# A change to a kernel

A Trainium2 kernel in raw Bass. Each change is traced through the code before it is run; then its result is given, and at the end why.

## The inputs

From the reference program:

~~~python
D_MODEL = 1024
BATCH = 1
SEQ = 1024
DEPTH = 1
ATTN_HEADS = 16
ATTN_KV_HEADS = 4
ATTN_HEAD_DIM = 64
ATTN_GROUPS = ATTN_HEADS // ATTN_KV_HEADS
ATTN_WIDTH = ATTN_HEADS * ATTN_HEAD_DIM
ATTN_KV_WIDTH = ATTN_KV_HEADS * ATTN_HEAD_DIM
WINDOW = 128
ATTN_BLOCK = 128
MLSTM_HEADS = 8
MLSTM_QK_DIM = 64
MLSTM_V_DIM = 128
MLSTM_QK_WIDTH = MLSTM_HEADS * MLSTM_QK_DIM
MLSTM_V_WIDTH = MLSTM_HEADS * MLSTM_V_DIM
MLSTM_CHUNK = 64
CONV_WIDTH = 4
FORGET_BIAS_LO = 3.0
FORGET_BIAS_HI = 6.0
M_INIT = -1e30
RMS_EPS = 1e-6
SPLIT_SIZES = (ATTN_WIDTH, ATTN_KV_WIDTH, ATTN_KV_WIDTH, ATTN_WIDTH,
               MLSTM_QK_WIDTH, MLSTM_QK_WIDTH, MLSTM_V_WIDTH, MLSTM_HEADS, MLSTM_HEADS,
               MLSTM_V_WIDTH, MLSTM_V_WIDTH, D_MODEL, D_MODEL)
SPLIT_IDX = tuple(sum(SPLIT_SIZES[:i + 1]) for i in range(len(SPLIT_SIZES) - 1))
PROJ_WIDTH = sum(SPLIT_SIZES)
F_GATE_OFFSET = sum(SPLIT_SIZES[:8])
kernel_name = 'hybrid_swa_sink_mlstm_gated_merge'
def setup_inputs(seed: int = 0) -> dict:
    key = jax.random.key(seed)
    ks = jax.random.split(key, 12)
    nrm = jax.random.normal
    x = nrm(ks[0], (BATCH, SEQ, D_MODEL), jnp.float32)
    norm_w = 1.0 + 0.02 * nrm(ks[1], (DEPTH, D_MODEL), jnp.float32)
    w_in = nrm(ks[2], (DEPTH, D_MODEL, PROJ_WIDTH), jnp.float32) * (D_MODEL ** -0.5)
    b_in = 0.01 * nrm(ks[3], (DEPTH, PROJ_WIDTH), jnp.float32)
    b_in = b_in.at[:, F_GATE_OFFSET:F_GATE_OFFSET + MLSTM_HEADS].add(
        jnp.linspace(FORGET_BIAS_LO, FORGET_BIAS_HI, MLSTM_HEADS, dtype=jnp.float32))
    attn_sinks = 0.5 * nrm(ks[4], (DEPTH, ATTN_HEADS), jnp.float32)
    conv_w = nrm(ks[5], (DEPTH, CONV_WIDTH, 2 * MLSTM_QK_WIDTH), jnp.float32) * (CONV_WIDTH ** -0.5)
    conv_b = 0.01 * nrm(ks[6], (DEPTH, 2 * MLSTM_QK_WIDTH), jnp.float32)
    mlstm_norm_w = 1.0 + 0.02 * nrm(ks[7], (DEPTH, MLSTM_V_WIDTH), jnp.float32)
    w_branch_attn = nrm(ks[8], (DEPTH, ATTN_WIDTH, D_MODEL), jnp.float32) * (ATTN_WIDTH ** -0.5)
    w_branch_mlstm = nrm(ks[9], (DEPTH, MLSTM_V_WIDTH, D_MODEL), jnp.float32) * (MLSTM_V_WIDTH ** -0.5)
    w_out = nrm(ks[10], (DEPTH, D_MODEL, D_MODEL), jnp.float32) * (D_MODEL ** -0.5)
    final_norm_w = 1.0 + 0.02 * nrm(ks[11], (D_MODEL,), jnp.float32)
    return {'x': x, 'norm_w': norm_w, 'w_in': w_in, 'b_in': b_in, 'attn_sinks': attn_sinks,
            'conv_w': conv_w, 'conv_b': conv_b, 'mlstm_norm_w': mlstm_norm_w,
            'w_branch_attn': w_branch_attn, 'w_branch_mlstm': w_branch_mlstm,
            'w_out': w_out, 'final_norm_w': final_norm_w}
def setup_inputs(seed=0):
    import zlib
    import numpy as np
    out = dict(_drawn_inputs(seed))
    spreads = {}
    factors = {'norm_w': 6.757,
     'attn_sinks': 200.0,
     'conv_b': 64.0,
     'mlstm_norm_w': 110.849,
     'final_norm_w': 22.621}
    for name, (base, spread) in spreads.items():
        noise = np.random.default_rng([zlib.crc32(name.encode()), seed]).standard_normal(out[name].shape)
        drawn = base * np.exp(spread * noise) if base else spread * noise
        out[name] = __import__('jax').numpy.asarray(drawn.astype(out[name].dtype))
    for name, factor in factors.items():
        out[name] = (out[name] * factor).astype(out[name].dtype)
    return out
~~~

## The kernel

This version passes the check below. Parts that the changes do not touch are left out, as marked.

~~~python
import concourse.bass as bass
from concourse import mybir
from contextlib import ExitStack
F32 = mybir.dt.float32
F32R = mybir.dt.float32r
BF16 = mybir.dt.bfloat16
I8 = mybir.dt.int8
ALU = mybir.AluOpType
ACT = mybir.ActivationFunctionType
AXX = mybir.AxisListType.X
ds = bass.ds
P = 128
D = 1024
T = 1024
KT = D // P
NB = T // P
HEADS, KV, HD = 16, 4, 64
GR = HEADS // KV
MH, MK, MV = 8, 64, 128
PAIRS = MH // 2
EPS = 1e-6
NEG = -1e30
BANK = 512
KB = 1024
# ... lines 25 to 27 left out
R_NORM, R_MNORM, R_CONVW, R_CONVB, ROWS = 68, 76, 84, 116, 124
STD_TILES, BA, BM, BO = 5, 5, 13, 21
GATES = 1
TERMS = 3
MMS = 2 * KT * TERMS
KH = KT // 2
PRODUCT = KH * TERMS
PAIR = 7 * PRODUCT
WPAIRS = 32
OPAIRS = NB // 2
# ... lines 38 to 48 left out
def later(i):
# ... lines 50 to 66 left out
def build(nc, x, norm_w, w_in, b_in, sinks, conv_w, conv_b, mnorm_w, wba, wbm, w_out, fnorm_w, out):
    ctx = ExitStack()
    with ctx:
        def sem(name):
            return ctx.enter_context(nc.semaphore(name))
        BASE = 16512
        H_AT = BASE
        W_AT = H_AT + 112 * KB
        EV_AT = W_AT + 34 * KB
        M_AT = EV_AT + 8 * KB
        kept = [M_AT + 43744]
        def at(name, offset, shape, dt=F32):
            return nc.alloc_sbuf_tensor_at(name, shape, dt, offset=offset)
# ... lines 80 to 100 left out
        o11, o_s2, o12, o22, o_s3, o_s1, o_s4 = [h_block(name, n) for n, name in
                                                  enumerate(("o11", "o_s2", "o12", "o22", "o_s3", "o_s1", "o_s4"))]
        def h_full(name, n, part):
            return at(name, H_AT + 16 * KB * n + 8 * KB * part, [P, KH, BANK])
# ... lines 105 to 111 stand in the diff
        w22 = at("w22", W_AT + 6 * KB, [P, KH, P])
        t1 = at("t1", W_AT + 8 * KB, [P, KH, P])
        t2 = at("t2", W_AT + 10 * KB, [P, KH, P])
# ... lines 115 to 119 left out
        ring0, ring1 = ring(0, 26), ring(1, 30)
        w_raw = [at(f"w_raw{s}", W_AT + 4 * KB * s, [P, KT, P]) for s in range(2)]
        w_hi = [at(f"w_hi{s}", W_AT + o * KB, [P, KT, P], F32R) for s, o in enumerate((16, 8, 24))]
# ... lines 123 to 132 stand in the diff
        g_f = at("g_f", M_AT + 4096, [MH, T])
        f12 = at("f12", M_AT + 8224, [P, KH, BANK])
        s4_sum = at("s4_sum", M_AT + 20512, [P, KH, BANK])
# ... lines 136 to 173 left out
        merged = at("merged", M_AT, [P, KT, T])
        o_t2 = at("o_t2", M_AT + 32768, [P, KH, P])
        x_more = at("x_more", M_AT + 35488, [P, 2, T])
# ... lines 177 to 190 left out
        sumsq = sb("sumsq", [P, 2 * NB])
# ... lines 192 to 202 left out
        pair_decay = sb("pair_decay", [P, NB])
        pair_norm = sb("pair_norm", [P, 2])
        den = sb("den", [P, 2])
# ... lines 206 to 211 stand in the diff
        FRESH = 6
        X = [4, 5, 6, 7]
        O_BANKS = [(4, 5, 6, 7), (2, 3, 0, 1)]
# ... lines 215 to 219 left out
        scr_if = nc.dram_tensor("gates_scratch", [2, MH, T], F32).ap()
        scr_end = nc.dram_tensor("ends_scratch", [2, MH * NB, 1], F32).ap()
        scr_before = nc.dram_tensor("before_scratch", [MH, NB], F32).ap()
# ... lines 223 to 229 stand in the diff
        vectors_in = sem("vectors_in")
        x_in = [sem(f"x_in{t}") for t in range(NB)]
        gate_slot_clear = sem("gate_slot_clear")
        w_in_sem = [sem(f"w_landed{s}") for s in range(2)]
        w_split = sem("w_split")
        tile_done = sem("tile_done")
# ... lines 236 to 269 left out
        sum_made = sem("sum_made")
        w1_hi = sem("w1_hi")
        w2_hi = sem("w2_hi")
        w3_hi = sem("w3_hi")
        w4_hi = sem("w4_hi")
        w5_hi = sem("w5_hi")
        w6_hi = sem("w6_hi")
        w7_hi = sem("w7_hi")
        w1_ready = sem("w1_ready")
        w2_ready = sem("w2_ready")
        w3_ready = sem("w3_ready")
        w4_ready = sem("w4_ready")
        w5_ready = sem("w5_ready")
        w6_ready = sem("w6_ready")
        w7_ready = sem("w7_ready")
        p1_done = sem("p1_done")
        p2_done = sem("p2_done")
        p3_done = sem("p3_done")
        p4_done = sem("p4_done")
        p5_done = sem("p5_done")
        p6_done = sem("p6_done")
        p7_done = sem("p7_done")
        a_copied = sem("a_copied")
        b_out = sem("b_out")
        c_out = sem("c_out")
        c11_out = sem("c11_out")
        c12_out = sem("c12_out")
        c21_out = sem("c21_out")
        c22_out = sem("c22_out")
# ... lines 299 to 352 left out
        wo_sum = sem("wo_sum")
        wo_stored = sem("wo_stored")
        um_free = sem("um_free")
        wo_again = [sem(f"wo_again{n}") for n in range(3)]
        wo_hi_ready = sem("wo_hi_ready")
        wo_split = sem("wo_split")
        merged_ready = sem("merged_ready")
        merged_rest = sem("merged_rest")
        res_sumsq = sem("res_sumsq")
        res_var = sem("res_var")
        res_root = sem("res_root")
        y_ready = sem("y_ready")
        y_out = [sem(f"y_out{s}") for s in range(2)]
        passed = sem("passed")
        sp_passed = sem("sp_passed")
# ... lines 368 to 375 stand in the diff
            return q_T[:, j, token_half(h)]
        def z_dest(j, h):
# ... lines 378 to 383 stand in the diff
            return mz[:, j, token_half(h)]
        def ua_part(k):
# ... lines 386 to 397 left out
        block = ctx.enter_context(nc.Block())
# ... lines 399 to 401 left out
        x_rows = x.rearrange("(t p) d -> p t d", p=P)
        wo_rows = w_out.rearrange("(k p) n -> p k n", p=P)
        out_rows = out.rearrange("(t p) d -> p t d", p=P)
        @block.sync
        def _(sp):
            for t in range(4):
                sp.dma_start(xs[:, t, :], x_rows[:, t, :]).then_inc(x_in[t], 16)
            for row, src in ((R_Q, b_in[0:MI0]), (R_O, b_in[MO0:GM0 + D]), (R_NORM, norm_w),
                             (R_MNORM, mnorm_w), (R_CONVB, conv_b)):
                rows = src.shape[0] // P
# ... lines 412 to 520 left out
            sp.wait_ge(p3_done, WPAIRS)
            u_block(2, scr_m, UM_f[:, 2, 1], um_in)
            def weights(t0, tiles):
                cols = [c if isinstance(c, int) else sp.snap(c) for _, _, c in tiles]
                need = [n if isinstance(n, int) else sp.snap(n) for n in (t0 + j - 1 for j, _, _ in tiles)]
                for (j, src, _), c, n in zip(tiles, cols, need):
                    sp.wait_ge(w_split, n)
                    sp.sem_inc(sp_passed, 1)
                    s = slot(BA + j)
                    sp.dma_start(w_raw[s][:], src[:, :, ds(c, P)]).then_inc(w_in_sem[s], 16)
# ... lines 531 to 533 left out
            def output_weights():
                sp.wait_ge(tile_done, BM)
# ... lines 536 to 574 stand in the diff
            sp.wait_ge(v_out, 16 * 2)
            sp.wait_ge(ga_out, 16 * KV)
            sp.wait_ge(gm_out, 16 * PAIRS)
        @block.gpsimd
        def _(pool):
# ... lines 580 to 664 left out
            for j in range(2):
                s = slot(BA + j)
                pool.wait_ge(first_w_hi, j + 1)
                if j == 0:
                    pool.wait_ge(p2_done, WPAIRS)
                if j == 1:
                    pool.wait_ge(ua_ready, KT)
                nc.gpsimd.tensor_tensor(flat(w_lo[s][:]), flat(w_raw[s][:]), flat(w_hi[s][:]).bitcast(F32), ALU.subtract)\
                    .then_inc(w_split, 1)
            def split_tiles(i):
                for j in range(2):
                    s, t = slot(BA + j), BA + 2 * i + j
                    pool.wait_ge(w_in_sem[s], landed(BA + j) + 16 * i)
                    pool.wait_ge(tile_done, t - 1)
                    split(flat(w_raw[s][:]), flat(w_hi[s][:]), flat(w_lo[s][:]))
            with pool.Fori(1, KT) as i:
# ... lines 681 to 717 stand in the diff
            def dense(t, s, lo, hi, gate=None, halves=False):
                for m in range(lo, hi):
# ... lines 720 to 730 left out
                if hi == MMS:
                    mm.then_inc(tile_done, 1)
# ... lines 733 to 786 left out
            def turn_attention_v(n):
                pe.wait_ge(tile_out, 4 + n)
                for c in range(NB):
                    mm = nc.tensor.transpose(ps[:, X[2 * n + c // 4], (c % 4) * P:(c % 4 + 1) * P],
                                             ev[:, n, c * P:(c + 1) * P], ident[:])
# ... lines 792 to 799 stand in the diff
                    mm = nc.tensor.matmul(ps[:, bank, :], w[:, k, :], h[:, k, :], start=(m == 0), stop=(m == PRODUCT - 1))
                return mm
            def product_1(i, lo, hi):
                if lo == 0:
                    pe.wait_ge(w1_ready, i + 1)
                    until(pe, c21_out, i)
                mm = terms(BANK_A, ring0, h11, lo, hi)
                if hi == PRODUCT:
                    mm.then_inc(p1_done, 1)
            def product_6(i, lo, hi):
                if lo == 0:
                    pe.wait_ge(w6_ready, i + 1)
# ... lines 812 to 1005 left out
            def branch_a_step(i):
                if not later(i):
                    pe.wait_ge(c22_out, WPAIRS)
                branch(BA + 2 * i, 1, ua_part, None if later(i) else ua_landed)
                if not later(i):
                    pe.wait_ge(c12_out, WPAIRS)
# ... lines 1012 to 1015 left out
                branch(BM + 1 + 2 * i, 0, um_part, None, final(i, KT // 2))
            ended(pe, KT // 2, branch_m_step)
# ... lines 1018 to 1062 stand in the diff
        @block.scalar
        def _(act):
            A = nc.scalar.activation
            def squares_of(t):
                act.wait_ge(x_in[t], 16)
                act.drain()
                A(ev[:, 0, :], xs[:, t, :], ACT.Square, accum_out=sumsq[:, t:t + 1]).then_inc(x_sumsq, 1)
# ... lines 1070 to 1072 left out
            def high_parts(half):
                for k in range(KT):
                    act.wait_ge(x_turned, KT * half + k + 1)
                    A(H[half][k // KH][0][:, k % KH, :], ps[:, BANKS[half][k], :], ACT.Copy,
                      scale=par[:, R_NORM + k:R_NORM + k + 1]).then_inc(hT_hi_ready, 1)
# ... lines 1078 to 1303 left out
            def mlstm_step(p):
# ... lines 1305 to 1409 left out
                def sum_squares(c):
                    act.drain()
                    act.wait_ge(m_den, 8 * p + c + 1)
                    for j in range(2):
                        if j:
                            act.drain()
                        ins = A(junk[:], v1[:, c, j, 0:MV], ACT.Square, scale=den_inv[:, c, j:j + 1],
                                accum_out=sumsq[:, 2 * c + j:2 * c + j + 1])
                    return ins
                for c in range(NB):
# ... lines 1420 to 1426 left out
                    if c:
                        act.wait_ge(m_state, 8 * p + c)
                        for j in range(2):
                            ins = A(inter[:, j, :], ps[:, X[3], j * (MV + 1):(j + 1) * (MV + 1)], ACT.Copy,
                                    scale=tok_gate[:, c, 1, j:j + 1])
# ... lines 1432 to 1460 left out
            def gate_tanh_of(j, n):
                act.wait_ge(gate_in[j], 16 * n)
                A(ev[:, j, :], ev[:, j, :], ACT.Tanh, scale=0.5).then_inc(gate_tanh, 1)
            act.wait_ge(gm_out, 16 * PAIRS)
            def branch_a_step(i):
# ... lines 1466 to 1472 left out
                if not final(i, KT // 2):
                    for j in range(2):
                        A(UM[:, ds(i, 1), 0, j, :], UM_f[:, ds(i, 1), 1, j, :], ACT.Copy).then_inc(um_hi, 1)
                else:
                    act.wait_ge(mu_ready, PAIRS)
# ... lines 1478 to 1488 stand in the diff
                    act.wait_ge(tile_out, BM - 1 + n)
                else:
                    act.wait_ge(merged_ready, n - 1)
# ... lines 1492 to 1588 stand in the diff
            def variance(t):
                dve.wait_ge(x_sumsq, t + 1)
                V.tensor_scalar(rstd[:, t:t + 1], sumsq[:, t:t + 1], 1.0 / D, EPS, ALU.mult, ALU.add).then_inc(x_var, 1)
# ... lines 1592 to 1594 left out
            def normalised(t):
                inverse_root(t)
                dve.drain()
                V.tensor_scalar(xs[:, t, :], xs[:, t, :], rstd[:, t:t + 1], None, ALU.mult).then_inc(x_norm, 1)
            def low_parts(half):
                for k in range(KT):
                    hi, lo = H[half][k // KH]
                    dve.wait_ge(hT_hi_ready, KT * half + k + 1)
# ... lines 1603 to 1984 left out
            def branch_a_step(i):
                for j in range(2):
# ... lines 1987 to 1993 left out
                    V.tensor_tensor(lo, full, hi.bitcast(F32), ALU.subtract).then_inc(um_ready, 1)
                    dve.wait_ge(gate_tanh, n + 1)
                    dve.wait_ge(tile_done, BA + 1 + n)
# ... lines 1997 to 2005 stand in the diff
                if n == 2:
                    dve.wait_ge(wo_in, 16 * 4)
                    V.tensor_tensor(f_s1[:], f_o21[:], f_o22[:], ALU.add).then_inc(wo_sum, 1)
# ... lines 2009 to 2024 stand in the diff
                    ins = V.scalar_tensor_tensor(ev[:, j, part], ev[:, j, part], 1.0, dense_ps(BM + j)[:, part],
                                                 ALU.add, ALU.mult)
# ... lines 2027 to 2030 left out
                if last:
                    gated(slice(0, 2 * P)).then_inc(merged_ready, 1)
                else:
# ... lines 2034 to 2058 stand in the diff
                V.tensor_tensor(r, sumsq[:, 2 * j:2 * j + 1], sumsq[:, 2 * j + 1:2 * j + 2], ALU.add)
                dve.drain()
                V.tensor_scalar(r, r, 1.0 / D, EPS, ALU.mult, ALU.add).then_inc(res_var, 1)
# ... lines 2062 to 2122 stand in the diff
    import concourse.bacc as bacc
    from concourse.bass_utils import run_bass_kernel_spmd
    ins = {"x": x[0], "norm_w": norm_w[0], "w_in": w_in[0], "b_in": b_in[0], "attn_sinks": attn_sinks[0],
# ... lines 2126 to 2138 left out
~~~

## The check

Each version is built for the chip and then run in the instruction-level simulator with its race detector on. The run must end, and the outputs must be finite and agree with the reference within bounds. A version can fail by a data race, a semaphore race, a deadlock, NaN or inf, wrong values, a read of memory that it has not written, or a refusal by the build. The simulator fills memory that was never written with NaN and refuses most reads of bytes that still belong to an earlier tile. The race detector takes semaphore waits and drains, with what follows from them, as order. Queue order serves between TensorE's matmuls and transposes, except in the row-tile case below; on another engine it does not order a compute instruction's write after an earlier compute instruction's read, whatever the distance. It also counts as data races, when nothing orders them, two engines on one PSUM bank and 32-partition quadrant, reads included; two matmuls from different row tiles of one tiling mode into one bank and quadrant; and two Pool instructions in which different Q7 cores both read or both write the same 16 partitions, the cores being counted from each operand's start partition. A wait on an engine's compute instruction covers its earlier compute instructions. Most reads of SBUF or PSUM bytes last written under another tensor's name are refused, padding included.

## Change 1, to the kernel above

~~~diff
--- before.py
+++ after.py
@@ -105,7 +105,9 @@
         f_o11, f_o12, f_o22 = h_full("f_o11", 0, 1), h_full("f_o12", 2, 1), h_full("f_o22", 3, 1)
         f_o21, f_s1, f_s3 = h_full("f_o21", 1, 1), h_full("f_s1", 1, 0), h_full("f_s3", 1, 1)
         f_s2, f_s4 = h_full("f_s2", 1, 1), h_full("f_s4", 1, 0)
-        f_again = [h_full(f"f_again{n}", n, 1) for n in (4, 5, 6)]
+        s3_hi = at("s3_hi", H_AT + 32 * KB, [P, KH, BANK], F32R)
+        s3_lo = at("s3_lo", H_AT + 24 * KB, [P, KH, BANK], F32R)
+        f_again = [h_full(f"f_again{n}", n, 1) for n in (5, 6)]
         w11 = at("w11", W_AT, [P, KH, P])
         w21 = at("w21", W_AT + 2 * KB, [P, KH, P])
         w12 = at("w12", W_AT + 4 * KB, [P, KH, P])
@@ -123,10 +125,12 @@
         w_lo = [at(f"w_lo{s}", W_AT + (o + 4) * KB, [P, KT, P], F32R) for s, o in enumerate((16, 8, 24))]
         um_hi67 = at("um_hi67", W_AT + 26 * KB, [P, 2, T], F32R)
         o_ring = [(at(f"o_ring{n}_hi", W_AT + o * KB, [P, KH, P], F32R),
-                   at(f"o_ring{n}_lo", W_AT + (o + 2) * KB, [P, KH, P], F32R)) for n, o in enumerate((8, 12, 16, 20, 26))]
+                   at(f"o_ring{n}_lo", W_AT + (o + 2) * KB, [P, KH, P], F32R)) for n, o in enumerate((8, 12, 4, 26, 30))]
         o_t1 = at("o_t1", W_AT + 24 * KB, [P, KH, P])
-        o_t3 = at("o_t3", W_AT + 30 * KB, [P, KH, P])
-        o_t4 = at("o_t4", W_AT + 32 * KB, [P, KH, P])
+        o_t3 = at("o_t3", W_AT, [P, KH, P])
+        o_t4 = at("o_t4", W_AT + 2 * KB, [P, KH, P])
+        fnw = at("fnw", W_AT + 16 * KB, [P, T])
+        squares = at("squares", W_AT + 20 * KB, [P, BANK])
         ev = at("ev", EV_AT, [P, 2, T])
         xs = at("xs", M_AT, [P, NB, T])
         g_i = at("g_i", M_AT, [MH, T])
@@ -206,6 +210,7 @@
         den_inv = sb("den_inv", [P, NB, 2])
         gate_T = sb("gate_T", [P, 4, MH, NB])
         c_in_order = at("c_in_order", kept[0], [P, T])
+        x_early = at("x_early", kept[0], [P, T])
         c_split = sb("c_split", [P, T], F32R)
         ps = ctx.enter_context(nc.psum_tensor("ps", [P, 8, BANK], F32))
         BANKS = [[0, 2, 4, 5, 6, 7, 1, 3], [4, 5, 1, 3, 6, 7, 4, 5]]
@@ -223,7 +228,8 @@
         scr_decay = nc.dram_tensor("decay_scratch", [MH * NB, 1], F32).ap()
         scr_u = nc.dram_tensor("u_scratch", [KT, P, T], F32).ap()
         scr_m = nc.dram_tensor("m_scratch", [KT, P, T], F32).ap()
-        scr_s = nc.dram_tensor("s_scratch", [3, P, KH, BANK], F32).ap()
+        scr_s = nc.dram_tensor("s_scratch", [2, P, KH, BANK], F32).ap()
+        scr_split = nc.dram_tensor("s_split_scratch", [2, P, KH, BANK], F32).ap()
         scr_a = nc.dram_tensor("ga_scratch", [KT, P, T], F32).ap()
         scr_g = nc.dram_tensor("gm_scratch", [KT, P, T], F32).ap()
         params_in = sem("params_in")
@@ -368,8 +374,6 @@
         def merged_part(half, o, j):
             n = 2 * o + j
             return merged[:, KH * half:KH * half + KH, n * P:(n + 1) * P]
-        fnw = w_raw[0][:].rearrange("p k n -> p (k n)")
-        squares = w_raw[1][:].rearrange("p k n -> p (k n)")
         def token_half(h):
             return slice(h * BANK, (h + 1) * BANK)
         def q_part(j, h):
@@ -378,6 +382,19 @@
             return silu_z[:, j, token_half(h)]
         def ev_part(j, h):
             return ev[:, j, token_half(h)]
+        def y_part(o, j, h, half=True):
+            part = slice(2 * h, 2 * h + 2) if half else slice(0, 4)
+            if o == 0:
+                return ev[:, j, :].rearrange("p (a n) -> p a n", a=4)[:, part, :]
+            return merged[:, 4 * j + part.start:4 * j + part.stop, 2 * P * (o - 1):2 * P * o]
+        def x_part(o, j, h):
+            rows = x_more[:, j, :] if o else x_early[:] if j else ev[:, 0, :]
+            return rows.rearrange("p (a n) -> p a n", a=4)[:, 2 * h:2 * h + 2, :]
+        def out_part(t, h, half):
+            rows = out_rows[:, t, :].rearrange("p (a n) -> p a n", a=4)
+            return rows[:, 2 * h:2 * h + 2, :] if half else rows
+        def o_bank(bank):
+            return ps[:, bank, :].rearrange("p (a n) -> p a n", a=2)
         def raw_part(j, h):
             return raw[:, j, 3 + h * BANK:3 + (h + 1) * BANK]
         def mz_dest(j, h):
@@ -536,39 +553,46 @@
                 for half, dst in ((0, f_o11), (0, f_o21), (1, f_o22), (1, f_o12)):
                     first = BANK if dst in (f_o21, f_o22) else 0
                     sp.dma_start(dst[:], wo_rows[:, KH * half:KH * half + KH, first:first + BANK]).then_inc(wo_in, 16)
-            def keep_sum(n, made, f):
-                sp.wait_ge(wo_sum, made)
-                sp.dma_start(scr_s[n], f[:]).then_inc(wo_stored, 16)
             for i in range(KT // 2):
                 weights(BM + 2 * i, [(0, wbm_cols, 2 * P * i), (1, wbm_cols, P + 2 * P * i)])
                 if i == 0:
                     output_weights()
-                if i == 1:
-                    keep_sum(1, 1, f_s1)
-                    keep_sum(0, 2, f_s3)
                 if i == 2:
-                    keep_sum(2, 4, f_s4)
-            sp.wait_ge(w_split, BO)
-            sp.dma_start(fnw, fnorm_w.partition_broadcast(P)).then_inc(vectors_in, 16)
-            sp.wait_ge(wo_stored, 16 * 3)
-            for n in range(3):
-                sp.wait_ge(um_free, n + 1)
-                sp.dma_start(f_again[n][:], scr_s[n]).then_inc(wo_again[n], 16)
+                    sp.wait_ge(wo_sum, 1)
+                    sp.dma_start(scr_s[0], f_s1[:]).then_inc(wo_stored, 16)
+                    sp.wait_ge(wo_hi_ready, 1)
+                    sp.dma_start(scr_split[0], s3_hi[:].bitcast(F32)).then_inc(wo_stored, 16)
+                    sp.wait_ge(wo_sum, 3)
+                    sp.dma_start(scr_split[1], s3_lo[:].bitcast(F32)).then_inc(wo_stored, 16)
+            sp.wait_ge(wo_sum, 5)
+            sp.dma_start(scr_s[1], f_s4[:]).then_inc(wo_stored, 16)
+            sp.dma_start(x_early[:], x_rows[:, 1, :]).then_inc(x_in[1], 16)
+            sp.wait_ge(merged_ready, KT - 1)
+            sp.dma_start(ev[:, 0, :], x_rows[:, 0, :]).then_inc(x_in[0], 16)
+            sp.wait_ge(wo_stored, 16 * 4)
+            sp.wait_ge(um_free, 1)
+            for part in range(2):
+                sp.dma_start(o_s3[part][:].bitcast(F32), scr_split[part]).then_inc(wo_again[0], 16)
+            for n in range(2):
+                sp.wait_ge(um_free, n + 2)
+                sp.dma_start(f_again[n][:], scr_s[n]).then_inc(wo_again[n + 1], 16)
             sp.wait_ge(tile_done, BO)
             for j in range(2):
-                sp.dma_start(x_more[:, j, :], x_rows[:, j, :]).then_inc(x_in[j], 16)
+                sp.dma_start(x_more[:, j, :], x_rows[:, 2 + j, :]).then_inc(x_in[2 + j], 16)
+            sp.dma_start(fnw[:], fnorm_w.partition_broadcast(P)).then_inc(vectors_in, 16)
             for o in range(OPAIRS):
                 last = o == OPAIRS - 1
+                if o and not last:
+                    for j in range(2):
+                        sp.wait_ge((c21_out, c22_out)[j], WPAIRS + o + 1)
+                        sp.dma_start(x_more[:, j, :], x_rows[:, 2 * o + j + 2, :]).then_inc(x_in[2 * o + j + 2], 16)
                 for j in range(2):
-                    if not last:
-                        sp.wait_ge((c21_out, c12_out)[j], WPAIRS + o + 1)
-                        sp.dma_start(x_more[:, j, :], x_rows[:, 2 * o + j + 2, :]).then_inc(x_in[j], 16)
                     sp.wait_ge(y_ready, 2 * o + j + 1)
-                    part = slice(0, BANK) if last and j == 1 else slice(0, D)
-                    sp.dma_start(out_rows[:, 2 * o + j, part], ev[:, j, part]).then_inc(y_out[j], 16)
+                    half = last and j == 1
+                    sp.dma_start(out_part(2 * o + j, 0, half), y_part(o, j, 0, half)).then_inc(y_out[j], 16)
                 if last:
                     sp.wait_ge(y_ready, NB + 1)
-                    sp.dma_start(out_rows[:, NB - 1, BANK:D], ev[:, 1, BANK:D]).then_inc(y_out[1], 16)
+                    sp.dma_start(out_part(NB - 1, 1, True), y_part(o, 1, 1, True)).then_inc(y_out[1], 16)
             for s in range(2):
                 sp.wait_ge(y_out[s], 16 * (NB // 2 + s))
                 sp.wait_ge(k_out[s], 16)
@@ -681,37 +705,42 @@
                 split_tiles(i)
             def sub(dst, a, b):
                 return nc.gpsimd.tensor_tensor(dst, a, b, ALU.subtract)
-            for o in range(OPAIRS):
+            def o_sum(dst, half_a, a, half_b, b, o, part):
+                right = merged_part(half_b, o, b) if half_b is not None else b
+                return sub(dst[:, part, :], merged_part(half_a, o, a)[:, part, :], right[:, part, :])
+            every, early, late = slice(0, KH), slice(0, KH - 1), slice(KH - 1, KH)
+            pool.wait_ge(merged_ready, KH)
+            o_sum(o_t1, 0, 1, 0, 0, 0, every).then_inc(sum_made, 1)
+            pool.wait_ge(w1_hi, WPAIRS + 1)
+            sub(o_ring[0][1][:], merged_part(0, 0, 0), o_ring[0][0][:].bitcast(F32)).then_inc(w1_ready, 1)
+            pool.wait_ge(merged_ready, KT - 1)
+            pool.drain()
+            o_sum(o_t2, 1, 1, None, o_t1, 0, early)
+            o_sum(o_t3, 1, 1, 0, 1, 0, early)
+            pool.drain()
+            o_sum(o_t4, 1, 0, None, o_t2, 0, early)
+            pool.wait_ge(merged_ready, KT)
+            o_sum(o_t2, 1, 1, None, o_t1, 0, late).then_inc(sum_made, 1)
+            o_sum(o_t3, 1, 1, 0, 1, 0, late).then_inc(sum_made, 1)
+            pool.drain()
+            o_sum(o_t4, 1, 0, None, o_t2, 0, late).then_inc(sum_made, 1)
+            pool.wait_ge(w6_hi, WPAIRS + 1)
+            sub(o_ring[1][1][:], o_t2[:], o_ring[1][0][:].bitcast(F32)).then_inc(w6_ready, 1)
+            pool.wait_ge(merged_rest, 1)
+            for o in range(1, OPAIRS):
                 i = WPAIRS + o
-                w11_o, w12_o = merged_part(0, o, 0), merged_part(0, o, 1)
-                w21_o, w22_o = merged_part(1, o, 0), merged_part(1, o, 1)
-                pool.wait_ge(merged_ready, KH)
-                if o:
-                    pool.wait_ge(merged_rest, 1)
-                    pool.wait_ge(w5_ready, i)
-                sub(o_t1[:], w12_o, w11_o).then_inc(sum_made, 1)
-                if o:
-                    pool.drain()
-                    sub(o_t2[:], w22_o, o_t1[:]).then_inc(sum_made, 1)
-                pool.wait_ge(w1_hi, i + 1)
-                sub(o_ring[0][1][:], w11_o, o_ring[0][0][:].bitcast(F32)).then_inc(w1_ready, 1)
-                if o == 0:
-                    pool.wait_ge(merged_ready, KT)
-                    pool.drain()
-                    sub(o_t2[:], w22_o, o_t1[:]).then_inc(sum_made, 1)
+                pool.wait_ge(w7_ready, i)
+                o_sum(o_t3, 1, 1, 0, 1, o, every).then_inc(sum_made, 1)
+                pool.wait_ge(w5_ready, i)
+                o_sum(o_t1, 0, 1, 0, 0, o, every).then_inc(sum_made, 1)
+                pool.drain()
+                pool.wait_ge(w6_ready, i)
+                o_sum(o_t2, 1, 1, None, o_t1, o, every).then_inc(sum_made, 1)
+                pool.drain()
+                pool.wait_ge(w4_ready, i)
+                o_sum(o_t4, 1, 0, None, o_t2, o, every).then_inc(sum_made, 1)
                 pool.wait_ge(w6_hi, i + 1)
                 sub(o_ring[1][1][:], o_t2[:], o_ring[1][0][:].bitcast(F32)).then_inc(w6_ready, 1)
-                if o:
-                    pool.wait_ge(w7_ready, i)
-                else:
-                    pool.wait_ge(tile_done, BO)
-                sub(o_t3[:], w22_o, w12_o).then_inc(sum_made, 1)
-                if o:
-                    pool.wait_ge(w4_ready, i)
-                sub(o_t4[:], w21_o, o_t2[:]).then_inc(sum_made, 1)
-                if o == 0:
-                    pool.wait_ge(w3_hi, i + 1)
-                    sub(o_ring[4][1][:], w22_o, o_ring[4][0][:].bitcast(F32)).then_inc(w3_ready, 1)
         @block.tensor
         def _(pe):
             W_SLOT = (0, 1, 2, 1, 0)
@@ -792,8 +821,10 @@
                 mm.then_inc(v_turned, 1)
             pe.wait_ge(s1_made, 1)
             turn_attention_v(0)
-            def terms(bank, weights, tokens, lo, hi):
+            def terms(bank, weights, tokens, lo, hi, late=None):
                 for m in range(lo, hi):
+                    if late is not None and m == PRODUCT - TERMS:
+                        late()
                     k, term = divmod(m, TERMS)
                     w = weights[(0, 0, 1)[term]]
                     h = tokens[(0, 1, 0)[term]]
@@ -1018,45 +1049,40 @@
             def output_pair(o):
                 i = WPAIRS + o
                 bank_a, bank_b, bank_c, bank_d = O_BANKS[o % 2]
-                def output_2():
-                    pe.wait_ge(w2_ready, i + 1)
-                    if o >= 2:
-                        pe.wait_ge(c12_out, i - 1)
-                    terms(bank_c, o_ring[2], o12, 0, PRODUCT).then_inc(p2_done, 1)
+                def w2_rest():
+                    pe.wait_ge(w2_ready, i + 2)
                 pe.wait_ge(w1_ready, i + 1)
                 if o == 0:
                     pe.wait_ge(wo_split, 4)
                 if o == 1:
                     pe.wait_ge(tile_out, BO)
                 if o >= 2:
-                    pe.wait_ge(c21_out, i - 1)
+                    pe.wait_ge(c12_out, i - 1)
                 terms(bank_a, o_ring[0], o11, 0, PRODUCT).then_inc(p1_done, 1)
                 if o == 0:
-                    output_2()
+                    pe.wait_ge(w2_ready, i + 1)
+                    terms(bank_c, o_ring[2], o12, 0, PRODUCT, late=w2_rest).then_inc(p2_done, 1)
                 pe.wait_ge(w6_ready, i + 1)
-                if o >= 2:
-                    pe.wait_ge(c22_out, i - 1)
                 terms(bank_b, o_ring[1], o_s2, 0, PRODUCT).then_inc(p6_done, 1)
                 if o:
-                    output_2()
-                pe.wait_ge(w7_ready, i + 1)
-                if o >= 2:
-                    pe.wait_ge(c_out, i - 1)
-                if o == 0:
-                    pe.wait_ge(wo_split, 5)
-                terms(bank_d, o_ring[3], o_s3, 0, PRODUCT).then_inc(p7_done, 1)
+                    pe.wait_ge(w2_ready, i + 2)
+                    terms(bank_c, o_ring[2], o12, 0, PRODUCT).then_inc(p2_done, 1)
                 pe.wait_ge(w4_ready, i + 1)
                 pe.wait_ge(a_copied, i + 1)
                 terms(bank_a, o_ring[0], o22, 0, PRODUCT).then_inc(p4_done, 1)
+                pe.wait_ge(w7_ready, i + 1)
+                if o == 0:
+                    pe.wait_ge(wo_again[0], 16 * 2)
+                terms(bank_d, o_ring[3], o_s3, 0, PRODUCT).then_inc(p7_done, 1)
                 pe.wait_ge(w5_ready, i + 1)
                 pe.wait_ge(b_out, i + 1)
                 if o == 0:
-                    pe.wait_ge(wo_split, 6)
+                    pe.wait_ge(wo_split, 5)
                 terms(bank_b, o_ring[1], o_s1, 0, PRODUCT).then_inc(p5_done, 1)
                 pe.wait_ge(w3_ready, i + 1)
                 pe.wait_ge(c11_out, i + 1)
                 if o == 0:
-                    pe.wait_ge(wo_split, 7)
+                    pe.wait_ge(wo_split, 6)
                 terms(bank_c, o_ring[4], o_s4, 0, PRODUCT).then_inc(p3_done, 1)
             for o in range(OPAIRS):
                 output_pair(o)
@@ -1478,11 +1504,8 @@
                     for j in range(2):
                         A(um_hi67[:, j, :], mz[:, j, :], ACT.Copy).then_inc(um_hi, 1)
             ended(act, KT // 2, branch_a_step)
-            def output_high(n, made, block, f):
-                act.wait_ge(wo_sum, made)
-                if n == 3:
-                    act.wait_ge(wo_stored, 16 * 3)
-                A(block[0][:], f[:], ACT.Copy).then_inc(wo_hi_ready, 1)
+            def output_high(hi, f):
+                A(hi[:], f[:], ACT.Copy).then_inc(wo_hi_ready, 1)
             for n in range(KT):
                 i, j = divmod(n, 2)
                 if n < 2:
@@ -1492,97 +1515,115 @@
                 gate_row(j, scr_g, n)
                 if n >= 1:
                     gate_tanh_of((n - 1) % 2, KT // 2 + (n - 1) // 2 + 1)
-                if n == 5:
-                    output_high(0, 3, o11, f_o11)
-                    output_high(1, 4, o12, f_o12)
+                if n == 3:
+                    act.wait_ge(wo_sum, 2)
+                    output_high(s3_hi, f_s3)
+                if n == 4:
+                    output_high(o11[0], f_o11)
+                    output_high(o22[0], f_o22)
                 if n == 6:
-                    output_high(2, 4, o22, f_o22)
-                    output_high(3, 4, o_s2, f_s2)
+                    act.wait_ge(wo_stored, 16 * 3)
+                    output_high(o12[0], f_o12)
             gate_tanh_of(1, KT)
+            act.wait_ge(wo_stored, 16 * 4)
+            output_high(o_s2[0], f_s2)
             def o_high(n, src):
                 return A(o_ring[n][0][:], src, ACT.Copy)
+            def sums_made(o, first_pair, later):
+                act.wait_ge(sum_made, 4 * (WPAIRS + o) + (later if o else first_pair))
             def o_high_1(o):
                 if o == 0:
+                    act.wait_ge(merged_ready, KH)
                     act.wait_ge(tile_done, BO - 1)
                 else:
+                    act.wait_ge(merged_rest, 1)
                     act.wait_ge(p4_done, WPAIRS + o)
                 o_high(0, merged_part(0, o, 0)).then_inc(w1_hi, 1)
-            def o_high_6(o):
-                act.wait_ge(sum_made, 4 * (WPAIRS + o) + 2)
-                if o:
-                    act.wait_ge(p5_done, WPAIRS + o)
-                o_high(1, o_t2[:]).then_inc(w6_hi, 1)
             def o_high_2(o):
-                if o:
-                    act.wait_ge(p2_done, WPAIRS + o)
-                else:
-                    act.wait_ge(merged_ready, KT)
-                    act.wait_ge(tile_done, BO)
+                act.wait_ge(merged_rest, 1)
+                act.wait_ge(p2_done, WPAIRS + o)
                 o_high(2, merged_part(1, o, 0)).then_inc(w2_hi, 1)
-            def o_high_7(o):
-                act.wait_ge(sum_made, 4 * (WPAIRS + o) + 3)
-                if o:
-                    act.wait_ge(p7_done, WPAIRS + o)
-                o_high(3, o_t3[:]).then_inc(w7_hi, 1)
+            def first_high_2(part):
+                A(o_ring[2][0][:, part, :], merged_part(1, 0, 0)[:, part, :], ACT.Copy).then_inc(w2_hi, 1)
             def o_high_3(o):
                 if o:
                     act.wait_ge(p3_done, WPAIRS + o)
                 o_high(4, merged_part(1, o, 1)).then_inc(w3_hi, 1)
             def o_high_4(o):
-                act.wait_ge(sum_made, 4 * (WPAIRS + o) + 4)
+                sums_made(o, 4, 4)
                 act.wait_ge(p1_done, WPAIRS + o + 1)
                 o_high(0, o_t4[:]).then_inc(w4_hi, 1)
             def o_high_5(o):
+                sums_made(o, 1, 2)
                 act.wait_ge(p6_done, WPAIRS + o + 1)
                 o_high(1, o_t1[:]).then_inc(w5_hi, 1)
+            def o_high_6(o):
+                sums_made(o, 2, 3)
+                if o:
+                    act.wait_ge(p5_done, WPAIRS + o)
+                o_high(1, o_t2[:]).then_inc(w6_hi, 1)
+            def o_high_7(o):
+                sums_made(o, 3, 1)
+                if o:
+                    act.wait_ge(p7_done, WPAIRS + o)
+                else:
+                    act.wait_ge(tile_done, BO)
+                o_high(3, o_t3[:]).then_inc(w7_hi, 1)
             def again_high(n, block):
-                act.wait_ge(wo_again[n], 16)
+                act.wait_ge(wo_again[n + 1], 16)
                 A(block[0][:], f_again[n][:], ACT.Copy).then_inc(wo_hi_ready, 1)
-            def square(o, n, j, half):
-                part = token_half(half)
-                act.wait_ge((c11_out, c21_out, c22_out, c12_out)[n], WPAIRS + o + 1)
-                A(squares[:, part], ev[:, j, part], ACT.Square, accum_out=sumsq[:, 2 * j + half:2 * j + half + 1])\
-                    .then_inc(res_sumsq, 1)
+            def square(o, done, j, half):
+                act.wait_ge(done, WPAIRS + o + 1)
+                n = 2 * j + half
+                A(squares[:].rearrange("p (a n) -> p a n", a=2), y_part(o, j, half), ACT.Square,
+                  accum_out=sumsq[:, n:n + 1]).then_inc(res_sumsq, 1)
             def res_root_of(o, j):
                 act.wait_ge(res_var, 2 * o + j + 1)
                 A(rstd[:, j:j + 1], rstd[:, j:j + 1], ACT.Sqrt).then_inc(res_root, 1)
-            act.wait_ge(merged_ready, KH)
             o_high_1(0)
-            o_high_2(0)
+            act.wait_ge(merged_ready, KT - 1)
+            act.wait_ge(w_split, BO - 1)
+            first_high_2(slice(0, KH - 1))
+            act.wait_ge(merged_ready, KT)
+            first_high_2(slice(KH - 1, KH))
             o_high_6(0)
             for o in range(OPAIRS):
                 last = o == OPAIRS - 1
                 act.wait_ge(p1_done, WPAIRS + o + 1)
+                if o == 0:
+                    act.wait_ge(merged_rest, 1)
+                A(y_part(o, 1, 0), o_bank(O_BANKS[o % 2][0]), ACT.Copy, scale=0.5).then_inc(a_copied, 1)
+                o_high_4(o)
                 if o:
-                    act.wait_ge(y_out[0], 16 * o)
-                A(ev[:, 0, 0:BANK], ps[:, O_BANKS[o % 2][0], :], ACT.Copy, scale=0.5).then_inc(a_copied, 1)
-                if o == 0:
-                    again_high(0, o_s3)
+                    res_root_of(o - 1, 1)
+                else:
                     o_high_7(0)
-                    again_high(1, o_s1)
-                o_high_4(o)
+                    o_high_3(0)
+                    again_high(0, o_s1)
                 o_high_5(o)
                 if o == 0:
-                    o_high_3(0)
-                    again_high(2, o_s4)
+                    again_high(1, o_s4)
+                    o_high_1(1)
                 if not last:
-                    act.wait_ge(merged_rest, 1)
                     o_high_2(o + 1)
-                square(o, 0, 0, 0)
+                if o:
+                    act.wait_ge(res_sumsq, 4 * o)
+                square(o, c11_out, 0, 0)
+                if o and not last:
+                    o_high_1(o + 1)
                 if not last:
-                    o_high_1(o + 1)
-                square(o, 1, 0, 1)
+                    o_high_7(o + 1)
+                act.wait_ge(res_sumsq, 4 * o + 1)
+                square(o, c21_out, 0, 1)
+                res_root_of(o, 0)
                 if not last:
                     o_high_6(o + 1)
-                act.wait_ge(res_sumsq, 4 * o + 2)
-                square(o, 2, 1, 1)
-                res_root_of(o, 0)
-                if not last:
-                    o_high_7(o + 1)
-                square(o, 3, 1, 0)
-                res_root_of(o, 1)
+                square(o, c22_out, 1, 1)
                 if not last:
                     o_high_3(o + 1)
+                act.wait_ge(res_sumsq, 4 * o + 3)
+                square(o, c12_out, 1, 0)
+            res_root_of(OPAIRS - 1, 1)
         @block.vector
         def _(dve):
             V = nc.vector
@@ -1997,9 +2038,12 @@
                     V.scalar_tensor_tensor(merged[:, ds(n, 1), :].rearrange("p a n -> p (a n)"), ev[:, j, :], 1.0,
                                            dense_ps(BA + j), ALU.add, ALU.mult).then_inc(tile_out, 1)
             ended(dve, KT // 2, branch_a_step)
-            def output_low(n, block, f):
+            def output_low(n, lo, hi, f):
                 dve.wait_ge(wo_hi_ready, n)
-                V.tensor_tensor(block[1][:], f[:], block[0][:].bitcast(F32), ALU.subtract).then_inc(wo_split, 1)
+                return V.tensor_tensor(lo[:], f[:], hi[:].bitcast(F32), ALU.subtract)
+            def first_low_2(part):
+                V.tensor_tensor(o_ring[2][1][:, part, :], merged_part(1, 0, 0)[:, part, :],
+                                o_ring[2][0][:, part, :].bitcast(F32), ALU.subtract).then_inc(w2_ready, 1)
             for n in range(KT):
                 i, j = divmod(n, 2)
                 last = n == KT - 1
@@ -2009,16 +2053,20 @@
                     dve.drain()
                     V.tensor_tensor(f_s3[:], f_o11[:], f_o21[:], ALU.subtract).then_inc(wo_sum, 1)
                 if n == 4:
-                    dve.wait_ge(wo_stored, 16 * 2)
+                    output_low(1, s3_lo, s3_hi, f_s3).then_inc(wo_sum, 1)
+                if n == 5:
+                    dve.wait_ge(wo_stored, 16 * 3)
                     V.tensor_tensor(f_s2[:], f_s1[:], f_o11[:], ALU.subtract).then_inc(wo_sum, 1)
                     dve.drain()
                     V.tensor_tensor(f_s4[:], f_o12[:], f_s2[:], ALU.subtract).then_inc(wo_sum, 1)
                 if n == 6:
-                    output_low(1, o11, f_o11)
-                    output_low(2, o12, f_o12)
-                if n == 7:
-                    output_low(3, o22, f_o22)
-                    output_low(4, o_s2, f_s2)
+                    output_low(2, o11[1], o11[0], f_o11).then_inc(wo_split, 1)
+                    output_low(3, o22[1], o22[0], f_o22).then_inc(wo_split, 1)
+                if last:
+                    output_low(4, o12[1], o12[0], f_o12).then_inc(wo_split, 1)
+                    output_low(5, o_s2[1], o_s2[0], f_s2).then_inc(wo_split, 1)
+                    dve.wait_ge(w2_hi, WPAIRS + 1)
+                    first_low_2(slice(0, KH - 1))
                 dve.wait_ge(gate_tanh, KT + n + 1)
                 dve.wait_ge(tile_done, BM + 1 + n)
                 def gated(part):
@@ -2034,25 +2082,26 @@
                     gated(slice(0, T)).then_inc(merged_ready, 1)
             def o_low(n, src):
                 return V.tensor_tensor(o_ring[n][1][:], src, o_ring[n][0][:].bitcast(F32), ALU.subtract)
+            def o_low_1(o):
+                dve.wait_ge(w1_hi, WPAIRS + o + 1)
+                o_low(0, merged_part(0, o, 0)).then_inc(w1_ready, 1)
             def o_low_2(o):
-                dve.wait_ge(w2_hi, WPAIRS + o + 1)
+                dve.wait_ge(w2_hi, WPAIRS + o + 2)
                 o_low(2, merged_part(1, o, 0)).then_inc(w2_ready, 1)
-            def o_low_7(o):
-                dve.wait_ge(w7_hi, WPAIRS + o + 1)
-                o_low(3, o_t3[:]).then_inc(w7_ready, 1)
+            def o_low_3(o):
+                dve.wait_ge(w3_hi, WPAIRS + o + 1)
+                o_low(4, merged_part(1, o, 1)).then_inc(w3_ready, 1)
             def o_low_4(o):
                 dve.wait_ge(w4_hi, WPAIRS + o + 1)
                 o_low(0, o_t4[:]).then_inc(w4_ready, 1)
             def o_low_5(o):
                 dve.wait_ge(w5_hi, WPAIRS + o + 1)
                 o_low(1, o_t1[:]).then_inc(w5_ready, 1)
-            def o_low_3(o):
-                dve.wait_ge(w3_hi, WPAIRS + o + 1)
-                o_low(4, merged_part(1, o, 1)).then_inc(w3_ready, 1)
+            def o_low_7(o):
+                dve.wait_ge(w7_hi, WPAIRS + o + 1)
+                o_low(3, o_t3[:]).then_inc(w7_ready, 1)
             def half_of(bank, dst, src):
-                return V.scalar_tensor_tensor(dst, ps[:, bank, :], 0.5, src, ALU.mult, ALU.add)
-            def x_part(j, h):
-                return x_more[:, j, token_half(h)]
+                return V.scalar_tensor_tensor(dst, o_bank(bank), 0.5, src, ALU.mult, ALU.add)
             def scaled(o, j):
                 r = rstd[:, j:j + 1]
                 dve.wait_ge(res_sumsq, 4 * o + 2 * j + 2)
@@ -2062,61 +2111,70 @@
                 dve.wait_ge(res_root, 2 * o + j + 1)
                 V.reciprocal(r, r)
                 dve.drain()
-                for part in (slice(0, BANK), slice(BANK, D)) if o == OPAIRS - 1 and j == 1 else (slice(0, D),):
-                    V.scalar_tensor_tensor(ev[:, j, part], ev[:, j, part], r, fnw[:, part], ALU.mult, ALU.mult)\
-                        .then_inc(y_ready, 1)
-            dve.wait_ge(vectors_in, 16 * 4)
-            o_low_2(0)
+                halves = o == OPAIRS - 1 and j == 1
+                for h in range(2 if halves else 1):
+                    y = y_part(o, j, h, halves)
+                    w = fnw[:].rearrange("p (a n) -> p a n", a=4)
+                    w = w[:, 2 * h:2 * h + 2, :] if halves else w
+                    V.scalar_tensor_tensor(y, y, r, w, ALU.mult, ALU.mult).then_inc(y_ready, 1)
+            dve.wait_ge(w2_hi, WPAIRS + 2)
+            first_low_2(slice(KH - 1, KH))
             gated(slice(2 * P, T)).then_inc(merged_rest, 1)
-            output_low(5, o_s3, f_again[0])
-            o_low_7(0)
             dve.drain()
             for o in range(OPAIRS):
                 i = WPAIRS + o
                 bank_a, bank_b, bank_c, bank_d = O_BANKS[o % 2]
                 last = o == OPAIRS - 1
-                if o:
-                    o_low_4(o)
+                c11, c21, c12, c22 = y_part(o, 0, 0), y_part(o, 0, 1), y_part(o, 1, 0), y_part(o, 1, 1)
+                dve.wait_ge(x_in[2 * o], 16 * 2)
                 dve.wait_ge(a_copied, i + 1)
+                half_of(bank_a, c11, x_part(o, 0, 0))
+                o_low_4(o)
+                if o == 0:
+                    o_low_7(0)
+                    o_low_3(0)
+                else:
+                    scaled(o - 1, 1)
                 dve.wait_ge(p6_done, i + 1)
-                if o:
-                    dve.wait_ge(y_out[1], 16 * o)
-                half_of(bank_b, ev_part(1, 0), ev_part(0, 0)).then_inc(b_out, 1)
+                half_of(bank_b, c12, c12).then_inc(b_out, 1)
                 if o == 0:
-                    o_low_4(0)
-                    output_low(6, o_s1, f_again[1])
+                    output_low(6, o_s1[1], o_s1[0], f_again[0]).then_inc(wo_split, 1)
                 o_low_5(o)
-                dve.wait_ge(x_in[0], 16 * (o + 2))
-                V.tensor_tensor(ev_part(0, 0), ev_part(0, 0), x_part(0, 0), ALU.add)
                 dve.drain()
                 dve.wait_ge(p2_done, i + 1)
-                half_of(bank_c, ev_part(0, 0), ev_part(0, 0)).then_inc(c11_out, 1)
+                half_of(bank_c, c11, c11).then_inc(c11_out, 1)
                 if o == 0:
-                    output_low(7, o_s4, f_again[2])
-                dve.wait_ge(p7_done, i + 1)
-                half_of(bank_d, ev_part(1, 1), ev_part(1, 0)).then_inc(c_out, 1)
-                dve.drain()
-                V.tensor_tensor(x_part(0, 1), x_part(0, 1), ev_part(1, 1), ALU.add)
-                dve.wait_ge(x_in[1], 16 * (o + 2))
-                V.tensor_tensor(ev_part(1, 1), ev_part(1, 1), x_part(1, 1), ALU.add)
-                dve.drain()
-                dve.wait_ge(p4_done, i + 1)
-                half_of(bank_a, ev_part(0, 1), x_part(0, 1)).then_inc(c21_out, 1)
-                dve.wait_ge(p5_done, i + 1)
-                half_of(bank_b, ev_part(1, 0), ev_part(1, 0))
-                half_of(bank_b, ev_part(1, 1), ev_part(1, 1)).then_inc(c22_out, 1)
-                dve.drain()
-                V.tensor_tensor(ev_part(1, 0), ev_part(1, 0), x_part(1, 0), ALU.add)
+                    output_low(7, o_s4[1], o_s4[0], f_again[1]).then_inc(wo_split, 1)
+                    o_low_1(1)
                 if not last:
                     o_low_2(o + 1)
+                dve.wait_ge(p4_done, i + 1)
+                half_of(bank_a, c21, x_part(o, 0, 1))
+                if o and not last:
+                    o_low_1(o + 1)
+                dve.drain()
+                dve.wait_ge(p7_done, i + 1)
+                half_of(bank_d, c22, c12)
+                dve.drain()
+                V.tensor_tensor(c21, c21, c22, ALU.add).then_inc(c21_out, 1)
+                dve.drain()
+                dve.wait_ge(x_in[2 * o + 1], 16 * 2)
+                V.tensor_tensor(c22, c22, x_part(o, 1, 1), ALU.add)
+                V.tensor_tensor(c12, c12, x_part(o, 1, 0), ALU.add)
+                if not last:
+                    o_low_7(o + 1)
+                dve.drain()
+                dve.wait_ge(p5_done, i + 1)
+                half_of(bank_b, c22, c22).then_inc(c22_out, 1)
+                half_of(bank_b, c12, c12)
+                if o == 0:
+                    dve.wait_ge(vectors_in, 16 * 4)
                 scaled(o, 0)
                 dve.wait_ge(p3_done, i + 1)
-                half_of(bank_c, ev_part(1, 0), ev_part(1, 0)).then_inc(c12_out, 1)
-                if not last:
-                    o_low_7(o + 1)
-                scaled(o, 1)
+                half_of(bank_c, c12, c12).then_inc(c12_out, 1)
                 if not last:
                     o_low_3(o + 1)
+            scaled(OPAIRS - 1, 1)
 def kernel(x, norm_w, w_in, b_in, attn_sinks, conv_w, conv_b, mlstm_norm_w, w_branch_attn, w_branch_mlstm,
            w_out, final_norm_w):
     import numpy as np
~~~

### Trace

1. The diff, hunk by hunk.
 - H region: `s3_hi` at 32 KB, `s3_lo` at 24 KB, `f_again` for blocks 5 and 6.
 - W region: `o_ring` at 8/12/4/26/30 KB, `o_t3` at 0, `o_t4` at 2, `fnw` at 16, `squares` at 20.
 - `x_early` at `kept[0]`; DRAM `scr_s[2]` and `scr_split[2]`.
 - Helpers `y_part`, `x_part`, `out_part`, `o_bank`. From pair 1 on, results go into `merged`.
 - SP: new stores, reloads and x loads.
 - Pool: first pair in early/late pieces. PE: p4 before p7, new waits.
 - ACT and DVE: new order, new counts for `w2_hi`, `sum_made`, `wo_hi_ready`, `wo_sum`, `wo_split`.

2. H bytes. DVE n=2 writes `f_s1` (16 KB, `wo_sum` 1), drains, then writes `f_s3` (24 KB, 2). ACT n=3 waits `wo_sum` 2 and writes `s3_hi`; those bytes are free because the `wo_in` loads follow `tile_done` BM. DVE n=4 waits `wo_hi_ready` 1 and writes `s3_lo` over `f_s3` element by element (`wo_sum` 3). SP stores `f_s1`, `s3_hi`, `s3_lo`, reaching `wo_stored` 48. DVE n=5 waits 48 before `f_s2` covers `s3_lo` (4), drains, then `f_s4` covers `f_s1` (5). ACT n=6 waits 48 before `o12[0]` covers `s3_hi`. The fourth store waits `wo_sum` 5, so 48 cannot be met by a mix. ACT waits 64 before `o_s2[0]` covers `f_s4`.

3. Does `o12[1]` at n=7 overwrite `f_o12` while `f_s4` (n=5) still reads it? `wo_hi_ready` 4 itself does not follow `wo_sum` 5. But DVE n=6 waits `gate_tanh` 15, which ACT issues at n=7 after `merged_ready` 6, the increment of DVE's n=5 gating, issued after `f_s4`. That chain closes it.

4. Counts. `wo_hi_ready`: s3 1, o11 2, o22 3, o12 4, o_s2 5, o_s1 6, o_s4 7; `output_low` uses the same numbers. `wo_split`: 1 to 4 before p1, 5 for `o_s1`, 6 for `o_s4`; PE waits 4, 5, 6. `wo_again[0]` gets two DMAs and PE waits 32. The destination `.bitcast(F32)` with an F32 source avoids a cast, which the Trainium skill's DMA page leaves to GpSimd alone. Both parts of `o_s3` land after `um_free` 1, and the old code also wrote both halves of block 4 behind that wait.

5. W bytes. `o_ring[2]` (4 to 8 KB) covers `w_raw[1]`. `slot` is left out, but `W_SLOT` ends in 1, 0 for tiles 3 and 4, and the old ring at 8 KB was written after `tile_done` 20. Both put tile 19 in slot 1, so `w_split` 20 ends its reads. `o_t3` and `o_t4` cover `w_raw[0]`, whose last reader is Pool's split of tile 20; `pool.drain()` stands before `o_t3`. `o_ring[3]` and `[4]` cover `um_hi67`; `o_high_7(0)` waits `tile_done` 21 and `o_high_3(0)` follows it. `fnw` loads after 21; `squares` is written much later.

6. Is `ev` or `x_early` loaded too early? Row 0 goes to `ev[:, 0, :]` after `merged_ready` 7, the n=6 gating, the last use of j=0. ACT writes `ev[:, 1, 0:512]` after `merged_rest` 1. `x_early` loads after `wo_sum` 5, with the printed W products long past; the uses of `c_in_order` are left out.

7. Pool sums. Pair 0 yields o_t1, o_t2, o_t3, o_t4 as 1..4; later pairs yield o_t3, o_t1, o_t2, o_t4. `sums_made` asks 4/4, 1/2, 2/3 and 3/1 for high 4, 5, 6, 7: it agrees. In later pairs `w7_ready`, `w5_ready`, `w6_ready`, `w4_ready` at i guard each overwrite, and the wait for `w6_ready` also covers Pool's earlier `o_t4` read of `o_t2`.

8. `w2_hi` and `w2_ready` reach 33 (k 0..2) and 34 (k 3) in pair 0, 35 in pair 1. PE waits 33, then 34 at m=9, the first k=3 term; later it waits i+2=35. `first_high_2` early reads rows 4..6 after `merged_ready` 7. DVE's early low part waits `w2_hi` 33, ordered after its own n=6 write. `w1_ready` changes from Pool (33) to DVE (34), which waits `w1_hi` 34 after `p4_done` 33, itself after PE passed 33.

9. Results in `merged`: pair 1 writes columns 0..255, pair 0's operands. `a_copied` waits `p1_done` 34; PE issues that after p3 of pair 0, and PE had waited for every ready count of pair 0. All operand reads by Pool, ACT and DVE are therefore over. DVE's writes follow `a_copied`. Pair 3 writes 512..767 and reads 768..1023. No output buffer is reused, so the removed `y_out` waits are not missed.

10. PSUM. DVE now reads bank_a for c11 after ACT's copy, while PE's p4 waits `a_copied`. Is that read covered? PE also waits `w4_ready` i+1, from `o_low_4`, issued after the c11 read on DVE, so it is. p5 waits `b_out`; p3 waits `c11_out`. Pair 2 waits `c12_out` 33, DVE's last bank read of pair 0, covering banks 4 to 7.

11. Values. c12 = .5(p1+p6); c11 = x+.5(p1+p2); c22 = c12+.5p7; c21 = x+.5p4+c22; then c22 and c12 gain x and .5p5, and c12 gains .5p3. These are the old sums. DVE drains separate each dependent pair. The [P,2,256] views match banks and output columns.

12. Deadlock, pair 0: ACT issues high 4, 7, 3, again 0, high 5, again 1, high 1(1), high 2(1) before squaring c11. DVE needs exactly w4, w7, w3, then 6, w5, 7, w1(1), w2(1) around c11. `o_high_7(1)` needs p7, whose inputs are ready. Pair 1: `res_root_of(0,1)` needs `res_var` 2, after `o_low_4(1)`, and ACT's high 4 precedes it. Pair 3: `scaled(3,1)` follows all squares; `y_ready` ends at 9.

13. x rows: `x_more` gets rows 2,3 first, then 4,5 after `c21_out`/`c22_out` 34, and 6,7 after 35. DVE waits `x_in[2o]` and `x_in[2o+1]` at 32; SP needs only `y_ready` 2o to reach the load. `squares` and `sumsq` reuse is ordered by `res_sumsq` 4o, 4o+1, 4o+3 and by `res_var`.

14. The riskiest access is DVE's c11 read of bank_a beside p4, closed by `w4_ready`; next is the `merged` overwrite, closed by `p1_done`. What remains is the left-out `slot`, the `c_in_order` uses, and the builder's view of a DMA into float32r bytes. The forecast is a pass.

Verdict before the run: it passes the check (chance of passing: 80 in 100).

### Result

The version passed the check. It also gave the right result on a Trainium2 chip.

## Why change 1 passed

A near version failed with a data race:

~~~text
PsumBankConflict: PSUM bank conflict (core 0): DVE READ(ps) and the earlier Activation READ(ps) both use PSUM bank 4, partitions 0-31, and nothing orders them: the earlier instruction is Activation instruction #903 and engine DVE is only synchronized with Activation instructions through #901.
Prior Instruction I-7551 : ACT Activation wait:S[merged_rest]>=1 out=[dt.float32@ev_137_set+1024:[[2048, 128], [1, 512]]] in=[dt.float32@ps_set+2048:[[4096, 128], [1, 512]], 0, 0.5, 0] func=ActivationFunctionType.Copy  update:S[a_copied]++1
[cut]
~~~

From that version to this one:

~~~diff
--- before.py
+++ after.py
@@ -2128,5 +2128,5 @@
                 c11, c21, c12, c22 = y_part(o, 0, 0), y_part(o, 0, 1), y_part(o, 1, 0), y_part(o, 1, 1)
                 dve.wait_ge(x_in[2 * o], 16 * 2)
-                dve.wait_ge(p1_done, i + 1)
+                dve.wait_ge(a_copied, i + 1)
                 half_of(bank_a, c11, x_part(o, 0, 0))
                 o_low_4(o)
@@ -2136,5 +2136,4 @@
                 else:
                     scaled(o - 1, 1)
-                dve.wait_ge(a_copied, i + 1)
                 dve.wait_ge(p6_done, i + 1)
                 half_of(bank_b, c12, c12).then_inc(b_out, 1)
@@ -2142,4 +2141,5 @@
                     output_low(6, o_s1[1], o_s1[0], f_again[0]).then_inc(wo_split, 1)
                 o_low_5(o)
+                dve.drain()
                 dve.wait_ge(p2_done, i + 1)
                 half_of(bank_c, c11, c11).then_inc(c11_out, 1)
~~~

The place most easily broken is the opening of each output pair, where ACT and DVE both read `bank_a`. ACT runs `A(y_part(o, 1, 0), o_bank(O_BANKS[o % 2][0]), ACT.Copy, scale=0.5).then_inc(a_copied, 1)`, and DVE now reads the same bank in `half_of(bank_a, c11, x_part(o, 0, 0))`. The line that keeps them apart is `dve.wait_ge(a_copied, i + 1)`, standing before that read.

The near version waited there on `p1_done`, which orders DVE only after PE's product and leaves both readers free to start. Its `a_copied` wait came after the c11 read. The repair also adds a `dve.drain()` before `half_of(bank_c, c11, c11)`; it orders DVE's own c11 write before that read and has no part in the reported conflict. The message names this pair: DVE READ(ps) against the ACT Activation I-7551, which waits on `merged_rest` and updates `a_copied`, in bank 4, the first of `(4, 5, 6, 7)`. DVE was synchronized with ACT only through #901, while the copy is #903.

The deciding rule is that two engines may not use one PSUM bank and quadrant unordered, reads against reads included. The message shows it, and the Trainium skill's PSUM page states it with measurements: two readers on different engines that overlap in time on one bank and quadrant raise `PSUM_COLLISION` and mostly get wrong data. The near version on a chip: not run.

PE's later overwrite by p4 is held by its waits for `a_copied` and `w4_ready`.

The trace in hindsight. Step 10 comes nearest to deciding it. It places DVE's c11 read "after ACT's copy", which is true, but quotes no wait and asks only whether PE's p4 is held off. Step 14 likewise ranks the read against p4, never against ACT's read, so the actual risk was closed only in passing.

On recount the o of "`y_ready` 2o" in step 13 is read as SP's loop index, whose load fetches rows 2o+2 and 2o+3. For the rows that DVE awaits in pair o, SP needs only `y_ready` 2o-2. Gate count 15, m=9, high counts 33 to 35, `y_ready` 9 and x rows after 34 and 35 all agree.

Step 5 guesses the raw slot of tile 19 from `W_SLOT`, since `slot` is left out; step 6 rests on unseen uses of `c_in_order`. The pass settles both for the simulator, along with the builder's view of the float32r DMA destinations. The correct chip result covers only the behaviour that was run.

To carry over. When a change gives a second engine its own read of a PSUM bank, check that its wait covers the other reader's completion as well as the matmul that filled the bank.
